# A change to a kernel

A Trainium2 kernel in raw Bass. Each change is traced through the code before it is run; then its result is given, and at the end why.

## The inputs

From the reference program:

~~~python
D_MODEL = 1024
BATCH = 1
SEQ = 256
DEPTH = 2
N_MIXERS = 2
CONV_WIDTH = 3
ATTN_GROUPS = ((128, 1), (512, 4), (2048, 16))
N_GROUPS = len(ATTN_GROUPS)
HEADS_PER_GROUP = 5
HEAD_DIM = 64
ATTN_WIDTH = N_GROUPS * HEADS_PER_GROUP * HEAD_DIM
ROPE_THETA = 10000.0
D_FF = 2816
N_EXPERTS = 8
TOP_K = 2
D_FF_EXPERT = 2816
RMS_EPS = 1e-6
N_EVEN = (DEPTH + 1) // 2
N_ODD = DEPTH // 2
GRID_W = 64
NA_HEADS = 4
SW_HEADS = 6
SW_KV_HEADS = 2
AX_HEADS = 6
AX_KV_HEADS = 2
MIX_WIDTH = (NA_HEADS + SW_HEADS + AX_HEADS) * HEAD_DIM
NA_WIN_ROWS = 8
NA_WIN_COLS = 16
SW_RADIUS = 128
BLOCK = 128
T5_BUCKETS = 32
T5_MAX_DIST = 128
FFN_HIDDEN = ((8 * D_MODEL + 3 * 256 - 1) // (3 * 256)) * 256
IN_SPLITS = (NA_HEADS * HEAD_DIM, NA_HEADS * HEAD_DIM, NA_HEADS * HEAD_DIM,
             SW_HEADS * HEAD_DIM, SW_KV_HEADS * HEAD_DIM, SW_KV_HEADS * HEAD_DIM,
             AX_HEADS * HEAD_DIM, AX_KV_HEADS * HEAD_DIM, AX_KV_HEADS * HEAD_DIM)
IN_WIDTH = sum(IN_SPLITS)
def setup_inputs(seed=0):
    out = dict(first_inputs(seed))
    for name, value in second_inputs(seed + 1).items():
        if name != "x":
            out[name + "_2"] = value
    return out
def setup_inputs(seed=0):
    import zlib
    import numpy as np
    out = dict(_drawn_inputs(seed))
    spreads = {}
    factors = {'g_attn_2': 8.0,
     'rpb_na_2': 5.952,
     'sink_sw_2': 8.0,
     't5_table_2': 7.857,
     'gq_ax_2': 8.0,
     'gk_ax_2': 8.0,
     'g_group_2': 8.0,
     'g_ffn_2': 8.0,
     'g_final_2': 5.45}
    for name, (base, spread) in spreads.items():
        noise = np.random.default_rng([zlib.crc32(name.encode()), seed]).standard_normal(out[name].shape)
        drawn = base * np.exp(spread * noise) if base else spread * noise
        out[name] = __import__('jax').numpy.asarray(drawn.astype(out[name].dtype))
    for name, factor in factors.items():
        out[name] = (out[name] * factor).astype(out[name].dtype)
    return out
~~~

## The kernel

This version passes the check below. Parts that the changes do not touch are left out, as marked.

~~~python
import math
from contextlib import ExitStack
import concourse.bass as bass
import numpy as np
from concourse import mybir
F32 = mybir.dt.float32
F32R = mybir.dt.float32r
I32 = mybir.dt.int32
U32 = mybir.dt.uint32
ALU = mybir.AluOpType
ACT = mybir.ActivationFunctionType
AXX = mybir.AxisListType.X
P = 128
S = 256
T = S // P
D = 1024
DC = D // P
F = 2816
FW = 256
STEPS = F // FW
FK = FW // P
E = 8
# ... lines 23 to 34 left out
REL = 2 * S - 1
UNIT = 1024
R = 11
H = 3
AHEAD = H
KR = 96
# ... lines 41 to 69 stand in the diff
        order += [(m, False, k, third) for k in range(DC) for third in range(2)]
        order += [(m, True, k, 2) for k in range(DC)]
    return order
MOD_ORDER = mod_order()
MOD_IN_CONV = MOD_GATE + MOD_COLS
MOD_OVER_FFN = 4 + (STEPS - 1) * STEP_UNITS - 2 * FK
# ... lines 76 to 112 left out
def build(nc, g, out, ctx):
    def sb(name, shape, dt=F32):
        return ctx.enter_context(nc.sbuf_tensor(name, shape, dt))
    def sem(name):
        return ctx.enter_context(nc.semaphore(name))
    x = sb("x_tokens", [P, T, D])
    xn = sb("x_normed", [P, T, D])
    hTh = sb("hT_high", [P, 10, S], F32R)
    hTl = sb("hT_low", [P, 10, S], F32R)
    table = sb("table", [P, C_W])
    cols = sb("cols", [P, V_ROWS])
# ... lines 124 to 131 stand in the diff
    mod_in = sb("mod_in", [P, MOD_SLOTS, MOD_W])
    raw = sb("raw_units", [P, R, UNIT])
    whi = sb("units_high", [P, H, UNIT], F32R)
    wlo = sb("units_low", [P, H, UNIT], F32R)
    small = sb("small", [P, 128])
    xstat = sb("head_stats", [P, 3, T, H2])
# ... lines 138 to 161 left out
    macc = ex("moe_sum", [P, T, D])
    yh = ex("y_high", [P, D], F32R)
    yl = ex("y_low", [P, D], F32R)
    hot = ex("gather_hot", [P, T, P])
    hotT = ex("scatter_hot", [P, S], F32R)
# ... lines 167 to 169 left out
    now = ex("rank_gate_now", [P, 2, T])
# ... lines 171 to 176 left out
    ps = ctx.enter_context(nc.psum_tensor("ps", [P, 8, 512], F32))
# ... lines 178 to 181 left out
    class Flow:
        def __init__(self, k):
            self.raw_in = [sem(f"raw_in{k}_{i}") for i in range(R)]
            self.hi = sem(f"unit_high{k}")
            self.lo = sem(f"unit_split{k}")
            self.used = sem(f"unit_used{k}")
            self.silu = sem(f"silu_done{k}")
            self.act = sem(f"act_done{k}")
            self.tr = sem(f"actT_in_psum{k}")
            self.ath = sem(f"actT_high{k}")
            self.atl = sem(f"actT_split{k}")
    fa, fb = Flow("A"), Flow("B")
# ... lines 194 to 201 left out
    s_min = [sem(f"mod_in{i}") for i in range(MOD_SLOTS)]
# ... lines 203 to 206 left out
    s_xn, s_htp, s_hth, s_htl = sem("xn_ready"), sem("hT_in_psum"), sem("hT_high_done"), sem("hT_split")
# ... lines 208 to 221 left out
    s_hb, s_hbe = sem("h_back_in_psum"), sem("h_tokens_ready")
    s_lg, s_le, s_lex, s_msk, s_rk, s_flag = (sem(n) for n in (
        "logits_in_psum", "top2_gap", "top2_exp", "route_masks", "ranks_in_psum", "passes_ready"))
# ... lines 225 to 231 stand in the diff
        v = kp(w)
        return lambda n: (v[:, 2 * (n % 4):2 * (n % 4) + 2, (n // 4) * width:(n // 4 + 1) * width], 2, width)
    def rows_source(w, rows=P):
        v = w.rearrange("(k p) n -> p k n", p=rows)
        return lambda n: (v[:, n, :], 1, D)
    def issue_unit(eng, f, n0, k, it, src, rows=P):
        n = n0 + k
        base = n - R + 1
        if not (isinstance(it, int) and base <= 0):
            eng.wait_ge(f.lo, base + FFN_UNITS * it)
        slot = raw[:rows, n % R, :]
        for dst, s in src(slot):
            eng.dma_start(dst, s).then_inc(f.raw_in[n % R], 16)
    def simple(sv, a, width):
        def put(slot):
            return [(slot[:, 0:a * width].rearrange("p (a n) -> p a n", a=a), sv)]
        return put
    def slot_table(kinds):
        seen, outv = [0] * R, []
        for n, loads in enumerate(kinds):
            seen[n % R] += 16 * loads
# ... lines 253 to 274 stand in the diff
        if not isinstance(it, int) or n >= H:
            eng.wait_ge(f.used, n - H + 1 + FFN_UNITS * it)
        eng.activation(whi[:rows, n % H, 0:width], raw[:rows, n % R, 0:width], ACT.Copy).then_inc(f.hi, 1)
    def split_low(eng, f, n, it=0, rows=P, width=UNIT):
        eng.wait_ge(f.hi, n + 1 + FFN_UNITS * it)
        eng.tensor_tensor(wlo[:rows, n % H, 0:width], raw[:rows, n % R, 0:width],
                          whi[:rows, n % H, 0:width].bitcast(F32), ALU.subtract).then_inc(f.lo, 1)
    def product(pe, dst, ah, al, bh, bl, start, stop, **kw):
# ... lines 283 to 292 stand in the diff
                    return [(v[:, :, 0, :], gv[:, 2 * u:2 * u + 2, j * FW:(j + 1) * FW]),
# ... lines 294 to 301 stand in the diff
        if m < 4:
            w, b = g["mod_w"][m // 2, m % 2], g["mod_b"][m // 2, m % 2:m % 2 + 1]
        else:
            l, s = (m - 4) // 2, (m - 4) % 2
            w = g["w_mod_2"][l][:, s * 3 * D:(s + 1) * 3 * D]
            b = g["b_mod_2"][l:l + 1, s * 3 * D:(s + 1) * 3 * D]
# ... lines 308 to 313 left out
    def _(sp):
        sp.dma_start(table[:, :], g["c_table"]).then_inc(s_table, 16)
        mod_at, gain_gone = [0], []
        def mods(n):
            for q in range(mod_at[0], mod_at[0] + n):
                m, _, k, third = MOD_ORDER[q]
                w = mod_source(m)[0]
                if q >= MOD_SLOTS:
                    sp.wait_ge(s_mused, q - MOD_SLOTS + 1)
                if q >= MOD_BEFORE_SECOND and q % MOD_SLOTS == 0 and not gain_gone:
                    sp.wait_ge(s_fgu, 1)
                    gain_gone.append(q)
                sp.dma_start(mod_in[:, q % MOD_SLOTS, :], w[k * P:(k + 1) * P, third * MOD_W:(third + 1) * MOD_W])\
                    .then_inc(s_min[q % MOD_SLOTS], 16)
            mod_at[0] += n
        def phase(f, n0, count, src, it=0, rows=P, between=0):
            for k in range(count):
                issue_unit(sp, f, n0, k, it, src(k), rows)
                mods(spread(between, min(count, MOD_OVER_FFN), k))
# ... lines 333 to 335 left out
        def rows_of(w, rows=P):
# ... lines 337 to 339 left out
        sp.dma_start(x[:, :, :], g["x"].rearrange("b (t p) d -> p (b t) d", p=P)).then_inc(s_x, 16)
        phase(fa, N_CONV_IN, 24, blocks(g["conv_w_in"][0], 512), between=MOD_IN_CONV)
        phase(fa, N_CONV_OUT, 8, rows_of(g["conv_w_out"][0]))
        phase(fa, N_FFN0, FFN_UNITS, ffn_source(g["ffn_w_gate"][0], g["ffn_w_up"][0], g["ffn_w_down"][0]),
              between=MOD_GATE + MOD_COLS)
        phase(fa, N_QKV1, 24, blocks(g["attn_w_qkv"][0], 480), between=MOD_GATE + MOD_COLS)
        phase(fa, N_WO1, W1 // KR, rows_of(g["attn_w_o"][0], KR), rows=KR)
        mods(MOD_GATE + MOD_COLS)
# ... lines 348 to 365 stand in the diff
        for l in range(2):
            n0 = l * LAYER_UNITS
            phase(fb, n0 + N_IN2, 16, lambda k: blocks(g["w_in_2"][l], 512)(4 * ORDER_IN2[k // 4] + k % 4),
                  between=MOD_GATE)
            phase(fb, n0 + N_WO2, 8, rows_of(g["w_o_2"][l]))
            mods(MOD_COLS)
            phase(fb, n0 + N_FFN2, FFN_UNITS,
                  ffn_source(g["w_gu_2"][l][:, 0:F], g["w_gu_2"][l][:, F:2 * F], g["w_down_2"][l]),
                  between=MOD_GATE + (MOD_COLS if l == 0 else 0))
        sp.wait_ge(s_mused, len(MOD_ORDER))
        sp.dma_start(mod_in[:, 0, :], g["g_final_2"].partition_broadcast(P)).then_inc(s_fg, 16)
        sp.wait_ge(s_res, 9)
        sp.dma_start(out.rearrange("b (t p) d -> p (b t) d", p=P), x[:, :, :]).then_inc(s_store, 16)
        sp.wait_ge(s_store, 16)
    @block.gpsimd
    def _(pool):
        pool.memset(vecs, 0.0).then_inc(s_vz, 1)
        pool.wait_ge(s_vz, 1)
        rows = [(V_NORM, 32, g["norm_g"].rearrange("a b (k p) -> (a b k) p", p=P)),
# ... lines 385 to 392 left out
        for m in range(8):
# ... lines 394 to 396 left out
            pool.memset(mod_acc[:, 0:2 * D], 0.0).then_inc(s_az, 1)
            pool.wait_ge(s_az, m + 1)
            pool.dma_start(mod_acc[0:1, 0:2 * D], bias[:, 0:2 * D]).then_inc(s_bias, 16)
            if m:
                pool.wait_ge(s_gred, m)
            pool.memset(mod_acc[:, 2 * D:3 * D], 0.0).then_inc(s_gz, 1)
            pool.wait_ge(s_gz, m + 1)
            pool.dma_start(mod_acc[0:1, 2 * D:3 * D], bias[:, 2 * D:3 * D]).then_inc(s_gbias, 16)
# ... lines 405 to 410 left out
    HT = lambda s: 8 * s
# ... lines 412 to 432 left out
    def _(pe):
# ... lines 434 to 442 left out
        def sum_cols(m):
            pe.wait_ge(s_mused, mods_done(m, False))
            if m == 0:
                pe.wait_ge(s_cols, 1)
            for c in range(2 * DC):
                last = pe.matmul(ps[:, 7, c:c + 1], mod_acc[:, c * P:(c + 1) * P], ones[:, 0:1], start=True, stop=True)
            last.then_inc(s_mred, 1)
# ... lines 450 to 466 left out
        def conv_in():
            for n in range(24):
# ... lines 469 to 476 left out
                for ci in range(4):
                    bank = 2 * (nb % 2) + ci // 2
# ... lines 479 to 499 left out
        def project_in(f, n0, nblocks, width, s, q0):
            for b in range(nblocks):
# ... lines 502 to 504 left out
                for kpair in range(4):
# ... lines 506 to 517 left out
                    last.then_inc(f.used, 1)
# ... lines 519 to 547 left out
        def attention(a):
# ... lines 549 to 552 left out
            width = QKV2 if second else QKV1
            for i in range(n + 2):
                if i < n:
                    qc, qh, kc, kh, _ = heads[i]
# ... lines 557 to 587 left out
        def y_transposes(a):
# ... lines 589 to 591 left out
            for pair in range(chunks // 2):
                if pair >= 4:
                    pe.wait_ge(s_yTl, 2 * YT0[a] + 2)
                for i in range(2):
                    c = 2 * pair + i
                    for t in range(T):
# ... lines 598 to 618 stand in the diff
                                last = product(pe, ps[:, 4 + t, :],
                                               hTh[:, k, t * P:(t + 1) * P], hTl[:, k, t * P:(t + 1) * P],
                                               whi[:, n % H, kk * 512:(kk + 1) * 512],
# ... lines 622 to 657 stand in the diff
        conv_in()
        pe.wait_ge(s_htl, HT(1))
        sum_gate(0)
# ... lines 661 to 668 stand in the diff
        pe.wait_ge(s_htl, HT(3))
        sum_gate(2)
        sum_cols(3)
# ... lines 672 to 676 left out
        pe.wait_ge(s_htl, HT(4))
# ... lines 678 to 696 left out
        pe.matmul(ps[:, 6, 2 * E:3 * E], ones, m0, start=True, stop=False)
        pe.matmul(ps[:, 6, 2 * E:3 * E], ones, m1, start=False, stop=True).then_inc(s_rk, 1)
        def gather(value):
            pe.wait_ge(s_hot, value)
            for c in range(DC):
                for t in range(T):
# ... lines 703 to 751 stand in the diff
            sum_gate(s)
            pe.wait_ge(s_mga, s + 1)
            qk_transposes(1 + l)
            attention(1 + l)
            y_transposes(1 + l)
# ... lines 757 to 764 stand in the diff
        def link(ins):
            chain[0] += 1
# ... lines 767 to 782 left out
        def mod_gate(m):
# ... lines 784 to 786 left out
            ac.activation(gate_bc[:, :], ps[:, 4:6, :].rearrange("p a b -> p (a b)"), ACT.Copy).then_inc(s_mga, 1)
        def hT_high(s):
            ac.wait_ge(s_mcol, s + 1)
            for c in range(DC):
                ac.wait_ge(s_htp, 4 * s + c // 2 + 1)
                ac.activation(hTh[:, c, :], ps[:, 4 + c // 2, (c % 2) * S:(c % 2 + 1) * S], ACT.Identity,
                              scale=mod_ab[:, s % 2, 0, c:c + 1], bias=mod_ab[:, s % 2, 1, c:c + 1])\
                    .then_inc(s_hth, 1)
# ... lines 795 to 818 stand in the diff
            n, i0 = len(head_list(second)), HEADS_BEFORE[a]
            for i in range(n + 1):
                if i >= 1:
# ... lines 822 to 826 left out
                    ac.activation(probT[:, j % 2, :, :].rearrange("p a b -> p (a b)")[:, 0:w],
                                  ps[:, 6 + j % 2, 0:w], ACT.Copy).then_inc(s_pte, 1)
# ... lines 829 to 842 left out
        def bias_load(a, i):
            l = a - 1
            slot = i % 2
# ... lines 846 to 849 left out
            if i < 4:
                for t in range(T):
                    for r2 in range(2):
# ... lines 853 to 855 left out
                        ac.dma_start(dst, src).then_inc(s_bin[slot], 16)
            else:
                for t in range(T):
                    src = bass.AP(tensor=scratch.tensor, offset=(i - 4) * REL + P * t, ap=[[1, P], [1, S]])
                    ac.dma_start(masks[:, 1 + slot, t, :], src).then_inc(s_bin[slot], 16)
        YP0 = YT0
        def yT_high(a):
            w = KR if a == 0 else P
            chunks = W1 // KR if a == 0 else DC
            for c in range(chunks):
                ac.wait_ge(s_yTp, YP0[a] + c // 2 + 1)
                src = ps[0:w, 4 + (c // 2) % 4, (c % 2) * S:(c % 2 + 1) * S]
                if a == 0:
                    ac.activation(hTh[0:w, c, :], src, ACT.Copy).then_inc(s_yTh, 1)
                else:
                    gcol = V_GG + 8 * (a - 1) + c
                    ac.activation(hTh[0:w, c, :], src, ACT.Copy, scale=cols[:, gcol:gcol + 1]).then_inc(s_yTh, 1)
        ac.dma_start(rwf[:, :, :], g["router_w"][0].rearrange("(k p) e -> p k e", p=P)).then_inc(s_rw, 16)
        ac.wait_ge(s_rw, 16)
        ac.activation(rwh[:, :, :], rwf[:, :, :], ACT.Copy).then_inc(s_rwh, 1)
# ... lines 876 to 882 left out
        for nb in range(6):
# ... lines 884 to 886 left out
            if nb < 4:
                ac.wait_ge(fa.used, N_CONV_IN + 4 * nb + 4)
                for i in range(2):
                    dst = (bT, cT)[nb // 2][:, (nb % 2) * 1024 + i * 512:(nb % 2) * 1024 + (i + 1) * 512]
                    ac.activation(dst, ps[:, 2 * (nb % 2) + i, :], ACT.Copy).then_inc(s_cva, 1)
# ... lines 892 to 894 left out
        ac.wait_ge(fa.used, N_CONV_OUT)
        ac.activation(hTh[:, 0:DC, :].rearrange("p a b -> p (a b)"), cT, ACT.Copy).then_inc(s_cy, 1)
# ... lines 897 to 899 left out
        swiglu(fa, N_FFN0, 0, T, skip=AHEAD, hooks={STEPS: lambda: mod_gate(1)})
# ... lines 901 to 904 left out
        for b in range(6):
# ... lines 906 to 908 left out
            ac.wait_ge(fa.used, N_QKV1 + 4 * b + 4)
            ac.activation(qkv[:, b * 480:(b + 1) * 480], ps[:, 2 * (b % 2), 0:480], ACT.Copy).then_inc(s_qa, 1)
        mod_gate(2)
        for pair in range(8):
# ... lines 913 to 917 left out
            else:
                ac.activation(qkT[:, 2 * pair, :], src[:, 0:S], ACT.Copy)
                ac.activation(qkT[0:HD, 2 * pair + 1, :], src[0:HD, S:2 * S], ACT.Copy).then_inc(s_qte, 1)
# ... lines 921 to 934 left out
        def xe_high(v):
            ac.wait_ge(s_gat, v)
            ac.activation(hTh[:, 0:DC, 0:P], ps[:, 2:4, :].rearrange("p a (c s) -> p (a c) s", c=4), ACT.Copy)\
# ... lines 938 to 963 stand in the diff
            highs(fb, n0 + N_IN2, 0, AHEAD)
            hT_high(s)
# ... lines 966 to 969 left out
            for b in range(4):
# ... lines 971 to 973 left out
                ac.wait_ge(fb.used, n0 + N_IN2 + 4 * b + 4)
                c = ORDER_IN2[b]
                ac.activation(qkv[:, c * 512:(c + 1) * 512], ps[:, 2 * (b % 2), :], ACT.Copy).then_inc(s_qa, 1)
            mod_gate(s)
            for pair in range(7):
                ac.wait_ge(s_qtp, TRANS_BEFORE[1 + l] + pair + 1)
                ac.activation(qkT[:, 2 * pair:2 * pair + 2, :].rearrange("p a b -> p (a b)"),
                              ps[:, 4 + pair % 4, :], ACT.Copy).then_inc(s_qte, 1)
# ... lines 982 to 991 left out
    def _(ve):
# ... lines 993 to 1021 left out
        link(ve.scalar_tensor_tensor(out=sin_a, in0=rope_k[:, :, :], scalar=-c1, in1=cos_a, op0=ALU.mult, op1=ALU.add))
        link(ve.scalar_tensor_tensor(out=sin_a, in0=rope_k[:, :, :], scalar=-c2, in1=sin_a, op0=ALU.mult, op1=ALU.add))
        link(ve.scalar_tensor_tensor(out=sin_a, in0=rope_k[:, :, :], scalar=-c3, in1=sin_a, op0=ALU.mult, op1=ALU.add))
# ... lines 1025 to 1030 left out
        def mods(n):
            for q in range(mod_at[0], mod_at[0] + n):
                m, gate, k, third = MOD_ORDER[q]
# ... lines 1034 to 1037 left out
                ve.wait_ge(s_min[q % MOD_SLOTS], 16 * (q // MOD_SLOTS + 1))
                if k >= 1:
                    ve.wait_ge(s_mused, q if gate else q - 1)
# ... lines 1041 to 1083 left out
        def hT_low(s, whole=None):
            for pair in range(DC // 2):
# ... lines 1086 to 1093 left out
                for c in (2 * pair, 2 * pair + 1):
                    src = whole[:, c, :] if whole is not None else act[:, c % 2, :]
                    last = ve.tensor_tensor(hTl[:, c, :], src, hTh[:, c, :].bitcast(F32), ALU.subtract)
                    last.then_inc(s_htl, 1)
                ve.wait_ge(s_htl, 8 * s + 2 * pair + 2)
# ... lines 1099 to 1124 stand in the diff
            letters = "abc"[:len(shape) - 1]
            kw = {k: v for k, v in zip(letters, shape[1:])}
            tmp = [xn[:, :, :].rearrange("p a b -> p (a b)")[:, i * 512:i * 512 + n]
# ... lines 1128 to 1132 left out
            ve.tensor_tensor(view_a, tmp[0], tmp[1], ALU.subtract).then_inc(dch, 1)
# ... lines 1134 to 1143 left out
        def attention(a, extra=lambda i: None):
# ... lines 1145 to 1147 left out
            for i in range(n + 1):
                if i < n:
                    slot = i % 2
                    if second and i < 10:
                        BIN[slot][0] += 64 if i < 4 else 32
                        ve.wait_ge(s_bin[slot], BIN[slot][0])
# ... lines 1154 to 1182 left out
        def yT_low(a):
            w = KR if a == 0 else P
            chunks = W1 // KR if a == 0 else DC
            for pair in range(chunks // 2):
                ve.wait_ge(s_yTh, 2 * YT0[a] + 2 * pair + 2)
                for c in (2 * pair, 2 * pair + 1):
                    src = ps[0:w, 4 + pair % 4, (c % 2) * S:(c % 2 + 1) * S]
                    hi = hTh[0:w, c, :].bitcast(F32)
                    if a == 0:
                        ve.tensor_tensor(hTl[0:w, c, :], src, hi, ALU.subtract).then_inc(s_yTl, 1)
                    else:
                        gcol = V_GG + 8 * (a - 1) + c
                        ve.scalar_tensor_tensor(out=hTl[0:w, c, :], in0=src, scalar=cols[:, gcol:gcol + 1], in1=hi,
                                                op0=ALU.mult, op1=ALU.subtract).then_inc(s_yTl, 1)
# ... lines 1197 to 1199 left out
        ve.tensor_tensor(rwl[:, :, :], rwf[:, :, :], rwh[:, :, :].bitcast(F32), ALU.subtract).then_inc(s_rws, 1)
# ... lines 1201 to 1245 left out
        ve.tensor_tensor(hTl[:, 0:DC, :], cT, hTh[:, 0:DC, :].bitcast(F32), ALU.subtract).then_inc(s_cyT, 1)
        lows(fa, N_CONV_OUT, AHEAD, 8)
        ve.wait_ge(fa.used, N_FFN0)
# ... lines 1249 to 1253 left out
        swiglu(fa, N_FFN0, 0, T, skip=AHEAD, between=MOD_GATE + MOD_COLS)
        ve.wait_ge(fa.used, N_QKV1)
# ... lines 1256 to 1263 left out
        for b in range(6):
# ... lines 1265 to 1268 left out
            ve.wait_ge(fa.used, N_QKV1 + 4 * b + 4)
# ... lines 1270 to 1285 left out
        sm = xstat[:, 1, :, 0:H1].rearrange("p t (g h) -> p t g h", g=3)
# ... lines 1287 to 1314 left out
        yT_low(0)
        lows(fa, N_WO1, AHEAD, W1 // KR, KR)
        ve.wait_ge(fa.used, N_MOE)
# ... lines 1318 to 1327 stand in the diff
        i8 = table[:, C_I8:C_I8 + E]
        for t in range(T):
            link(ve.max(rt[:, 2, t, :], rt[:, 1, t, :]))
# ... lines 1331 to 1347 left out
        link(ve.scalar_tensor_tensor(out=rank[:, :, 0:E], in0=ps[:, 6, 0:T * E].rearrange("p (t e) -> p t e", t=T),
                                     scalar=1000.0, in1=rt[:, 0, :, :], op0=ALU.add, op1=ALU.mult))
# ... lines 1350 to 1352 left out
        link(ve.reduce_max(small[0:1, 10:11], ps[0:1, 6, 2 * E:3 * E], AXX))
        ve.tensor_scalar(flag[0:1, 0:1], small[0:1, 10:11], P + 0.5, None, ALU.is_gt).then_inc(s_flag, 1)
        for t in range(T):
            last = ve.tensor_scalar(hot[:, t, :], table[:, C_IO:C_IO + P], rank[:, t, 0:1], None, ALU.is_equal)
        last.then_inc(s_hot, 1)
        def xe_low(v):
# ... lines 1359 to 1374 stand in the diff
                ve.wait_ge(s_now, it + 1)
                for t in range(T):
# ... lines 1377 to 1401 stand in the diff
        for l in range(2):
            n0 = l * LAYER_UNITS
# ... lines 1404 to 1437 left out
            for b in range(4):
# ... lines 1439 to 1442 left out
                ve.wait_ge(fb.used, n0 + N_IN2 + 4 * b + 4)
# ... lines 1444 to 1513 left out
~~~

## The check

Each version is built for the chip and then run in the instruction-level simulator with its race detector on. The run must end, and the outputs must be finite and agree with the reference within bounds. A version can fail by a data race, a semaphore race, a deadlock, NaN or inf, wrong values, a read of memory that it has not written, or a refusal by the build. The simulator fills memory that was never written with NaN and refuses most reads of bytes that still belong to an earlier tile.

## Change 1, to the kernel above

~~~diff
--- before.py
+++ after.py
@@ -41,29 +41,46 @@
 STEP_UNITS = 4 + FK
 FFN_UNITS = STEPS * STEP_UNITS
 MOD_W = 1024
-MOD_SLOTS = 4
+MOD_SLOTS = 3
 MOD_COLS, MOD_GATE = 2 * DC, DC
 N_CONV_IN, N_CONV_OUT = 0, 24
 N_FFN0 = 32
 N_QKV1 = N_FFN0 + FFN_UNITS
 N_WO1 = N_QKV1 + 24
 N_MOE = N_WO1 + W1 // KR
-assert N_MOE % R == 0 and N_MOE % H == 0 and FFN_UNITS % R == 0 and FFN_UNITS % H == 0
+N_NEXT = N_MOE - 2 * FK
+assert FFN_UNITS % R == 0 and FFN_UNITS % H == 0
 N_IN2, N_WO2, N_FFN2 = 0, 16, 24
 LAYER_UNITS = N_FFN2 + FFN_UNITS
 V_NORM, V_C, V_CONV, V_GA, V_GF, V_GG, V_ROWS = 0, 32, 48, 72, 88, 104, 120
 C_ID, C_ONE, C_LT, C_IO, C_I8, C_FREQ, C_COS, C_SIN = 0, 128, 256, 384, 512, 520, 552, 616
 C_W = 680
-def ffn_order():
-    order = []
-    for j in range(STEPS + 2):
-        if j < STEPS:
-            order += [("gu", j, u) for u in range(4)]
-        if j >= 2:
-            order += [("down", j - 2, u) for u in range(FK)]
-    return order
-ORDER = ffn_order()
-POS = {key: k for k, key in enumerate(ORDER)}
+class Plan:
+    def __init__(self, steps, gate_up, since):
+        self.steps, self.gate_up, self.since, self.order = steps, gate_up, since, []
+        for j in steps:
+            if self.gu(j):
+                self.order += [("gu", j, u) for u in range(4)]
+            if self.down(j):
+                self.order += [("down", j - 2, u) for u in range(FK)]
+        self.pos = {key: k for k, key in enumerate(self.order)}
+    def gu(self, j):
+        return self.gate_up and j < STEPS
+    def turn(self, j):
+        return self.since <= j - 1 < STEPS
+    def down(self, j):
+        return self.since <= j - 2
+    def units(self, j):
+        return [k for k, (kind, i, _) in enumerate(self.order) if i == (j if kind == "gu" else j - 2)]
+    def loads(self):
+        return [2 if key[0] == "gu" else 1 for key in self.order]
+WHOLE = Plan(range(STEPS + 2), True, 0)
+FIRST = Plan(range(STEPS), True, 0)
+NEXT = Plan(range(STEPS), True, -2)
+LAST = Plan(range(2), False, -2)
+def act_slot(i):
+    i %= STEPS
+    return 2 if i == STEPS - 1 else i % 2
 def mod_order():
     order = []
     for m in range(8):
@@ -124,8 +141,8 @@
     silu_c = sb("silu_c", [P, 16])
     gu_silu = sb("gu_silu", [P, T, FW])
     act = sb("act", [P, T, FW])
-    aTh = sb("aT_high", [P, 2, FK, S], F32R)
-    aTl = sb("aT_low", [P, 2, FK, S], F32R)
+    aTh = sb("aT_high", [P, 3, FK, S], F32R)
+    aTl = sb("aT_low", [P, 3, FK, S], F32R)
     gate_bc = sb("gate_bc", [P, D])
     mod_ab = sb("mod_ab", [P, 2, 2, DC])
     mod_acc = sb("mod_acc", [P, 3 * D])
@@ -225,7 +242,6 @@
     s_hot, s_gat, s_xeh, s_xel = sem("gather_hot_ready"), sem("gathered"), sem("xe_high"), sem("xe_split")
     s_hTp, s_hTe = sem("hotT_in_psum"), sem("hotT_out")
     s_yh, s_yl, s_scat, s_macc = sem("y_high_done"), sem("y_split"), sem("scattered"), sem("moe_added")
-    s_mz = sem("moe_zeroed")
     s_store = sem("stored")
     kp = lambda w: w.rearrange("(k p) n -> p k n", p=P)
     def blocks_source(w, width):
@@ -253,22 +269,19 @@
             outv.append(seen[n % R])
         return outv, seen
     loads_a = [1] * N_MOE
-    for k, key in enumerate(ORDER):
-        if key[0] == "gu":
-            loads_a[N_FFN0 + k] = 2
-    in_a, seen_a = slot_table(loads_a)
-    moe_loads, moe_seen = slot_table([2 if key[0] == "gu" else 1 for key in ORDER])
+    loads_a[N_FFN0:N_FFN0 + FFN_UNITS] = WHOLE.loads()
+    in_a, seen_a = slot_table(loads_a + FIRST.loads() + NEXT.loads())
+    _, next_seen = slot_table([0] * (N_NEXT % R) + NEXT.loads())
     loads_b = []
     for _ in range(2):
-        loads_b += [1] * N_FFN2 + [2 if key[0] == "gu" else 1 for key in ORDER]
+        loads_b += [1] * N_FFN2 + WHOLE.loads()
     in_b, _ = slot_table(loads_b)
     def arrived(f, n, it):
         if f is fb:
             return f.raw_in[n % R], in_b[n]
-        if n < N_MOE:
+        if isinstance(it, int) and it == 0:
             return f.raw_in[n % R], in_a[n]
-        k = n - N_MOE
-        return f.raw_in[k % R], seen_a[k % R] + moe_loads[k] + it * moe_seen[k % R]
+        return f.raw_in[n % R], in_a[n + FFN_UNITS] - next_seen[n % R] + next_seen[n % R] * it
     def split_high(eng, f, n, it=0, rows=P, width=UNIT):
         sm, v = arrived(f, n, it)
         eng.wait_ge(sm, v)
@@ -283,10 +296,10 @@
         pe.matmul(dst, ah, bh, start=start, stop=False, **kw)
         pe.matmul(dst, ah, bl, start=False, stop=False, **kw)
         return pe.matmul(dst, al, bh, start=False, stop=stop, **kw)
-    def ffn_source(wg, wu, wd):
+    def ffn_source(wg, wu, wd, before=None, plan=WHOLE):
         gv, uv = kp(wg), kp(wu)
         def src(k):
-            kind, j, u = ORDER[k]
+            kind, j, u = plan.order[k]
             if kind == "gu":
                 def put(slot):
                     v = slot.rearrange("p (a b n) -> p a b n", a=2, b=2)
@@ -294,8 +307,8 @@
                             (v[:, :, 1, :], uv[:, 2 * u:2 * u + 2, j * FW:(j + 1) * FW])]
             else:
                 def put(slot):
-                    r0 = (j * FK + u) * P
-                    return [(slot[:, :], wd[r0:r0 + P, :])]
+                    r0 = (j % STEPS * FK + u) * P
+                    return [(slot[:, :], (before if j < 0 else wd)[r0:r0 + P, :])]
             return put
         return src
     def mod_source(m):
@@ -348,18 +361,22 @@
         wg = g["moe_w_gate"].rearrange("o e d f -> (o e d) f")
         wu = g["moe_w_up"].rearrange("o e d f -> (o e d) f")
         wd = g["moe_w_down"].rearrange("o e f d -> (o e f) d")
-        def experts_pass(it, e):
-            phase(fa, N_MOE, FFN_UNITS,
-                  ffn_source(wg[bass.ds(e * D, D), :], wu[bass.ds(e * D, D), :], wd[bass.ds(e * F, F), :]), it)
-        with sp.Fori(0, E) as it:
-            experts_pass(it, it)
+        def expert_units(plan, n0, it, e, prev):
+            phase(fa, n0, len(plan.order),
+                  ffn_source(wg[bass.ds(e * D, D), :], wu[bass.ds(e * D, D), :], wd[bass.ds(e * F, F), :],
+                             wd[bass.ds(prev * F, F), :], plan), it)
+        expert_units(FIRST, N_MOE, 0, 0, 0)
+        with sp.Fori(1, E) as it:
+            expert_units(NEXT, N_NEXT, it, it, it - 1)
         sp.wait_ge(s_flag, 1)
         more = sp.value_load(flag[0:1, 0:1], min_val=0, max_val=1)
         with sp.If(more > 0):
-            with sp.Fori(E, 2 * E) as it:
-                experts_pass(it, it - E)
+            expert_units(NEXT, N_NEXT, E, 0, E - 1)
+            with sp.Fori(E + 1, 2 * E) as it:
+                expert_units(NEXT, N_NEXT, it, it - E, it - E - 1)
         with sp.Else():
             sp.nop()
+        expert_units(LAST, N_NEXT, E + E * more, 0, E - 1)
         sp.wait_ge(s_mused, MOD_BEFORE_SECOND)
         sp.wait_ge(fa.lo, N_MOE + E * FFN_UNITS + E * FFN_UNITS * more)
         sp.dma_start(mod_in[:, 0, :], g["final_g"].partition_broadcast(P)).then_inc(s_fg, 16)
@@ -598,21 +615,20 @@
                         at = i * S + t * P
                         last = pe.transpose(ps[0:w, 4 + pair % 4, at:at + P], xn[:, t, c * w:(c + 1) * w], ident)
                 last.then_inc(s_yTp, 1)
-        def swiglu(f, n0, step0, tiles, it=0, first=(), hooks=None, gate=None):
+        def swiglu(f, n0, step0, tiles, plan=WHOLE, it=0, first=(), hooks={}, gate=None, ht=None):
             units, steps = FFN_UNITS * it, STEPS * it
-            for j in range(STEPS + 2):
-                if j < STEPS:
+            for j in plan.steps:
+                if plan.gu(j):
                     if j == 0:
                         for sm, v in first:
                             pe.wait_ge(sm, v)
                     else:
                         pe.wait_ge(f.act, step0 + j + steps)
                     for u in range(4):
-                        n = n0 + POS["gu", j, u]
+                        n = n0 + plan.pos["gu", j, u]
                         pe.wait_ge(f.lo, n + 1 + units)
-                        if j == 0 and first:
-                            if hooks is None:
-                                pe.wait_ge(s_htl, max(4, 2 * u + 2) + first_ht)
+                        if j == 0 and ht is not None:
+                            pe.wait_ge(s_htl, max(4, 2 * u + 2) + ht)
                         for t in range(tiles):
                             for kk in range(2):
                                 k = 2 * u + kk
@@ -622,36 +638,35 @@
                                                wlo[:, n % H, kk * 512:(kk + 1) * 512],
                                                start=k == 0, stop=k == DC - 1)
                         last.then_inc(f.used, 1)
-                if hooks is not None and ("before_T", j) in hooks:
-                    hooks["before_T", j]()
-                if 1 <= j <= STEPS:
+                if plan.turn(j):
                     i = j - 1
                     pe.wait_ge(f.act, step0 + i + 1 + steps)
-                    if not (isinstance(it, int) and step0 + i == 0):
+                    if not (isinstance(it, int) and step0 + i + steps == 0):
                         pe.wait_ge(f.atl, step0 + i + steps)
                     for t in range(tiles):
                         for kk in range(FK):
                             at = kk * S + t * P
                             last = pe.transpose(ps[:, 6, at:at + P], act[:, t, kk * P:(kk + 1) * P], ident)
                     last.then_inc(f.tr, 1)
-                if hooks is not None and ("after_T", j) in hooks:
-                    hooks["after_T", j]()
+                if j in hooks:
+                    hooks[j]()
                 if j == STEPS and gate is not None:
                     sum_gate(gate)
-                if j >= 2:
+                if plan.down(j):
                     i = j - 2
                     pe.wait_ge(f.atl, step0 + i + 1 + steps)
                     for kk in range(FK):
-                        n = n0 + POS["down", i, kk]
+                        n = n0 + plan.pos["down", i, kk]
                         pe.wait_ge(f.lo, n + 1 + units)
                         for t in range(tiles):
                             for half in range(2):
                                 last = product(pe, ps[:, 2 * t + half, :],
-                                               aTh[:, i % 2, kk, t * P:(t + 1) * P],
-                                               aTl[:, i % 2, kk, t * P:(t + 1) * P],
+                                               aTh[:, act_slot(i), kk, t * P:(t + 1) * P],
+                                               aTl[:, act_slot(i), kk, t * P:(t + 1) * P],
                                                whi[:, n % H, half * 512:(half + 1) * 512],
                                                wlo[:, n % H, half * 512:(half + 1) * 512],
-                                               start=i == 0 and kk == 0, stop=i == STEPS - 1 and kk == FK - 1)
+                                               start=i == 0 and kk == 0,
+                                               stop=i % STEPS == STEPS - 1 and kk == FK - 1)
                         last.then_inc(f.used, 1)
         sum_cols(0)
         normed_T(0)
@@ -661,8 +676,7 @@
         project_out(fa, N_CONV_OUT, DC, P, lambda k: (s_cyT, 1))
         sum_cols(1)
         normed_T(1)
-        first_ht = HT(1)
-        swiglu(fa, N_FFN0, 0, T, first=[(s_htl, HT(1) + 4)], gate=1)
+        swiglu(fa, N_FFN0, 0, T, ht=HT(1), gate=1)
         sum_cols(2)
         normed_T(2)
         project_in(fa, N_QKV1, 6, 480, 2, 0)
@@ -703,49 +717,58 @@
                     last = pe.matmul(ps[:, 2 + c // 4, (c % 4) * P:(c % 4 + 1) * P], xn[:, t, c * P:(c + 1) * P],
                                      hot[:, t, :], start=t == 0, stop=t == T - 1)
             last.then_inc(s_gat, 1)
-        def scatter(t, yl_value, macc_value):
-            if t == 0:
-                pe.wait_ge(s_yl, yl_value)
-                pe.wait_ge(s_hTe, yl_value)
-            pe.wait_ge(s_macc, macc_value)
+        def scatter(t, bank):
             for half in range(2):
-                pe.matmul(ps[:, 2 + half, :], hotT[:, t * P:(t + 1) * P], yh[:, half * 512:(half + 1) * 512],
+                pe.matmul(ps[:, bank + half, :], hotT[:, t * P:(t + 1) * P], yh[:, half * 512:(half + 1) * 512],
                           start=True, stop=False)
-                last = pe.matmul(ps[:, 2 + half, :], hotT[:, t * P:(t + 1) * P],
+                last = pe.matmul(ps[:, bank + half, :], hotT[:, t * P:(t + 1) * P],
                                  yl[:, half * 512:(half + 1) * 512], start=False, stop=True)
             last.then_inc(s_scat, 1)
         pe.wait_ge(s_hbe, 2)
         gather(1)
         pe.wait_ge(s_mga, 4)
-        def expert(it):
-            def scat0():
-                scatter(0, it + 1, 1 + 2 * it)
-            def scat1():
-                scatter(1, it + 1, 2 + 2 * it)
+        def expert(it, plan, n0):
+            before = plan is NEXT
+            def outputs_split():
+                pe.wait_ge(s_yl, it)
+                pe.wait_ge(s_hTe, it)
+            def scatter_0():
+                scatter(0, 2)
+            def scatter_1():
+                pe.wait_ge(s_macc, 2 * it)
+                scatter(1, 2)
             def hot_T():
                 for t in range(T):
                     last = pe.transpose(ps[:, 7, t * P:(t + 1) * P], hot[:, t, :], ident)
                 last.then_inc(s_hTp, 1)
-            swiglu(fa, N_MOE, STEPS, 1, it, first=[(s_xel, it + 1), (fa.act, STEPS + STEPS * it)],
-                   hooks={("after_T", 1): scat0, ("after_T", 2): scat1, ("after_T", 3): hot_T,
-                          ("before_T", STEPS): lambda: gather(it + 2)})
-        with pe.Fori(0, E) as it:
-            expert(it)
+            hooks = {2: outputs_split, 3: scatter_0, 4: scatter_1} if before else {}
+            hooks[5] = hot_T
+            hooks[STEPS - 2] = lambda: gather(it + 2)
+            swiglu(fa, n0, STEPS, 1, plan, it, first=[(s_xel, it + 1), (fa.act, STEPS + STEPS * it)], hooks=hooks)
+        expert(0, FIRST, N_MOE)
+        with pe.Fori(1, E) as it:
+            expert(it, NEXT, N_NEXT)
         pe.wait_ge(s_flag, 1)
         more = pe.value_load(flag[0:1, 0:1], min_val=0, max_val=1)
         with pe.If(more > 0):
             with pe.Fori(E, 2 * E) as it:
-                expert(it)
+                expert(it, NEXT, N_NEXT)
         with pe.Else():
             pe.nop()
         done = E + E * more
+        swiglu(fa, N_NEXT, STEPS, 1, LAST, done)
+        sum_cols(4)
         pe.wait_ge(s_xel, done + 1)
-        scatter(0, done + 1, 1 + 2 * done)
-        scatter(1, done + 1, 2 + 2 * done)
+        pe.wait_ge(fa.act, STEPS + STEPS * done)
+        pe.wait_ge(s_yl, done)
+        pe.wait_ge(s_hTe, done)
+        scatter(0, 2)
+        scatter(1, 4)
         for l in range(2):
             n0 = l * LAYER_UNITS
             s = 4 + 2 * l
-            sum_cols(s)
+            if l:
+                sum_cols(s)
             normed_T(s)
             project_in(fb, n0 + N_IN2, 4, 512, s, 6 + 4 * l)
             pe.wait_ge(s_htl, HT(s + 1))
@@ -757,8 +780,7 @@
             project_out(fb, n0 + N_WO2, DC, P, lambda k: (s_yTl, 2 * YT0[1 + l] + k + 1))
             sum_cols(s + 1)
             normed_T(s + 1)
-            first_ht = HT(s + 1)
-            swiglu(fb, n0 + N_FFN2, l * STEPS, T, first=[(s_htl, HT(s + 1) + 4)], gate=s + 1)
+            swiglu(fb, n0 + N_FFN2, l * STEPS, T, ht=HT(s + 1), gate=s + 1)
     @block.scalar
     def _(ac):
         chain = [0]
@@ -795,24 +817,25 @@
         def highs(f, n0, a, b, rows=P, width=UNIT):
             for k in range(a, b):
                 split_high(ac, f, n0 + k, 0, rows, width)
-        def swiglu(f, n0, step0, tiles, it=0, skip=0, hooks=None):
-            for j in range(STEPS + 2):
-                ks = [POS[key] for key in ORDER if (key[0] == "gu" and key[1] == j) or (key[0] == "down" and key[1] == j - 2)]
-                for k in ks:
+        def swiglu(f, n0, step0, tiles, plan=WHOLE, it=0, skip=0, hooks={}):
+            for j in plan.steps:
+                for i, k in enumerate(plan.units(j)):
                     if k >= skip:
                         split_high(ac, f, n0 + k, it)
-                if j < STEPS:
-                    ac.wait_ge(f.used, n0 + POS["gu", j, 3] + 1 + FFN_UNITS * it)
-                    if not (isinstance(it, int) and step0 + j == 0):
+                    if (j, i) in hooks:
+                        hooks[j, i]()
+                if plan.gu(j):
+                    ac.wait_ge(f.used, n0 + plan.pos["gu", j, 3] + 1 + FFN_UNITS * it)
+                    if not (isinstance(it, int) and step0 + j + STEPS * it == 0):
                         ac.wait_ge(f.act, step0 + j + STEPS * it)
                     ac.activation(gu_silu[:, 0:tiles, :], ps[:, 4:4 + tiles, 0:FW], ACT.Silu).then_inc(f.silu, 1)
-                if 1 <= j <= STEPS:
+                if plan.turn(j):
                     i = j - 1
                     ac.wait_ge(f.tr, step0 + i + 1 + STEPS * it)
-                    ac.activation(aTh[:, i % 2, :, 0:tiles * P],
+                    ac.activation(aTh[:, act_slot(i), :, 0:tiles * P],
                                   ps[:, 6, :].rearrange("p (k s) -> p k s", k=FK)[:, :, 0:tiles * P], ACT.Copy)\
                         .then_inc(f.ath, 1)
-                if hooks is not None and j in hooks:
+                if j in hooks:
                     hooks[j]()
         def attention(a):
             second = a > 0
@@ -938,26 +961,36 @@
                 .then_inc(s_xeh, 1)
         ac.wait_ge(s_lg, 1)
         xe_high(1)
-        ac.wait_ge(s_mz, 1)
-        def expert(it):
+        def y_high(it):
+            ac.wait_ge(fa.used, N_NEXT + NEXT.pos["down", -1, FK - 1] + 1 + FFN_UNITS * it)
+            ac.activation(yh[:, :], ps[:, 0:2, :].rearrange("p a b -> p (a b)"), ACT.Copy).then_inc(s_yh, 1)
+        def expert(it, plan, n0):
             def hotT_out():
                 ac.wait_ge(s_hTp, it + 1)
+                if plan is NEXT:
+                    ac.wait_ge(s_scat, 2 * it)
                 ac.activation(hotT[:, :], ps[:, 7, 0:S], ACT.Copy).then_inc(s_hTe, 1)
             def gathered():
+                ac.wait_ge(fa.used, n0 + plan.pos["gu", STEPS - 1, 3] + 1 + FFN_UNITS * it)
                 xe_high(it + 2)
-            swiglu(fa, N_MOE, STEPS, 1, it, hooks={3: hotT_out, STEPS: gathered})
-            ac.wait_ge(fa.used, N_MOE + FFN_UNITS + FFN_UNITS * it)
-            ac.wait_ge(s_scat, 2 + 2 * it)
-            ac.activation(yh[:, :], ps[:, 0:2, :].rearrange("p a b -> p (a b)"), ACT.Copy).then_inc(s_yh, 1)
-        with ac.Fori(0, E) as it:
-            expert(it)
+            hooks = {(2, 1): lambda: y_high(it)} if plan is NEXT else {}
+            hooks[5] = hotT_out
+            hooks[STEPS - 1, 4 + FK - 1] = gathered
+            swiglu(fa, n0, STEPS, 1, plan, it, hooks=hooks)
+        expert(0, FIRST, N_MOE)
+        with ac.Fori(1, E) as it:
+            expert(it, NEXT, N_NEXT)
         ac.wait_ge(s_flag, 1)
         more = ac.value_load(flag[0:1, 0:1], min_val=0, max_val=1)
         with ac.If(more > 0):
             with ac.Fori(E, 2 * E) as it:
-                expert(it)
+                expert(it, NEXT, N_NEXT)
         with ac.Else():
             ac.nop()
+        done = E + E * more
+        swiglu(fa, N_NEXT, STEPS, 1, LAST, done)
+        ac.wait_ge(fa.used, N_MOE + FFN_UNITS * done)
+        ac.activation(yh[:, :], ps[:, 0:2, :].rearrange("p a b -> p (a b)"), ACT.Copy).then_inc(s_yh, 1)
         for l in range(2):
             n0 = l * LAYER_UNITS
             s = 4 + 2 * l
@@ -1099,26 +1132,27 @@
         def lows(f, n0, a, b, rows=P, width=UNIT):
             for k in range(a, b):
                 split_low(ve, f, n0 + k, 0, rows, width)
-        def swiglu(f, n0, step0, tiles, it=0, skip=0, hooks=None, between=0):
-            for j in range(STEPS + 2):
-                ks = [POS[key] for key in ORDER if (key[0] == "gu" and key[1] == j) or (key[0] == "down" and key[1] == j - 2)]
-                for k in ks:
+        def swiglu(f, n0, step0, tiles, plan=WHOLE, it=0, skip=0, hooks={}, between=0):
+            for j in plan.steps:
+                for i, k in enumerate(plan.units(j)):
                     if k >= skip:
                         split_low(ve, f, n0 + k, it)
                     mods(spread(between, MOD_OVER_FFN, k))
-                if j < STEPS:
+                    if (j, i) in hooks:
+                        hooks[j, i]()
+                if plan.gu(j):
                     ve.wait_ge(f.silu, step0 + j + 1 + STEPS * it)
-                    if not (isinstance(it, int) and step0 + j == 0):
+                    if not (isinstance(it, int) and step0 + j + STEPS * it == 0):
                         ve.wait_ge(f.tr, step0 + j + STEPS * it)
                     ve.tensor_tensor(act[:, 0:tiles, :], gu_silu[:, 0:tiles, :], ps[:, 4:4 + tiles, FW:2 * FW],
                                      ALU.mult).then_inc(f.act, 1)
-                if 1 <= j <= STEPS:
+                if plan.turn(j):
                     i = j - 1
                     ve.wait_ge(f.ath, step0 + i + 1 + STEPS * it)
-                    ve.tensor_tensor(aTl[:, i % 2, :, 0:tiles * P],
+                    ve.tensor_tensor(aTl[:, act_slot(i), :, 0:tiles * P],
                                      ps[:, 6, :].rearrange("p (k s) -> p k s", k=FK)[:, :, 0:tiles * P],
-                                     aTh[:, i % 2, :, 0:tiles * P].bitcast(F32), ALU.subtract).then_inc(f.atl, 1)
-                if hooks is not None and j in hooks:
+                                     aTh[:, act_slot(i), :, 0:tiles * P].bitcast(F32), ALU.subtract).then_inc(f.atl, 1)
+                if j in hooks:
                     hooks[j]()
         def rotate(view_a, view_b, cs, sn, shape):
             n = int(np.prod(shape[1:]))
@@ -1318,10 +1352,6 @@
         residual(2, from_banks)
         norm(3)
         ve.memset(macc[:, :, :], 0.0).then_inc(s_macc, 1)
-        ve.memset(yh[:, :].bitcast(F32), 0.0)
-        ve.memset(yl[:, :].bitcast(F32), 0.0).then_inc(s_yl, 1)
-        ve.memset(hotT[:, :].bitcast(F32), 0.0).then_inc(s_hTe, 1)
-        ve.memset(now[:, :, :], 0.0).then_inc(s_mz, 1)
         hT_low(3, hf)
         ve.wait_ge(s_lg, 1)
         link(ve.tensor_copy(rt[:, 1, :, :], ps[:, 7, 0:T * E].rearrange("p (t e) -> p t e", t=T)))
@@ -1359,16 +1389,20 @@
             ve.wait_ge(s_xeh, v)
             ve.tensor_tensor(hTl[:, 0:DC, 0:P], ps[:, 2:4, :].rearrange("p a (c s) -> p (a c) s", c=4),
                              hTh[:, 0:DC, 0:P].bitcast(F32), ALU.subtract).then_inc(s_xel, 1)
-        def add_scattered(t, value):
+        def add_scattered(t, bank, value):
             ve.wait_ge(s_scat, value)
-            ve.scalar_tensor_tensor(out=macc[:, t, :], in0=ps[:, 2:4, :].rearrange("p a b -> p (a b)"),
+            ve.scalar_tensor_tensor(out=macc[:, t, :], in0=ps[:, bank:bank + 2, :].rearrange("p a b -> p (a b)"),
                                     scalar=now[:, 1, t:t + 1], in1=macc[:, t, :], op0=ALU.mult, op1=ALU.add)\
                 .then_inc(s_macc, 1)
+        def y_low(value):
+            ve.wait_ge(s_yh, value)
+            ve.tensor_tensor(yl[:, :], ps[:, 0:2, :].rearrange("p a b -> p (a b)"), yh[:, :].bitcast(F32),
+                             ALU.subtract).then_inc(s_yl, 1)
         xe_low(1)
-        def expert(it):
+        def expert(it, plan, n0):
             def next_hot():
                 ve.wait_ge(s_hTp, it + 1)
-                ve.wait_ge(s_macc, 3 + 2 * it)
+                ve.wait_ge(s_macc, 1 + 2 * it)
                 ve.tensor_copy(now[:, 1, :], gts[:, :, bass.ds(it, 1)].rearrange("p t o -> p (t o)"))
                 ve.tensor_copy(now[:, 0, :], rank[:, :, bass.ds(it + 1, 1)].rearrange("p t o -> p (t o)"))\
                     .then_inc(s_now, 1)
@@ -1377,25 +1411,30 @@
                     last = ve.tensor_scalar(hot[:, t, :], table[:, C_IO:C_IO + P], now[:, 0, t:t + 1], None,
                                             ALU.is_equal)
                 last.then_inc(s_hot, 1)
-            swiglu(fa, N_MOE, STEPS, 1, it,
-                   hooks={1: lambda: add_scattered(0, 1 + 2 * it), 2: lambda: add_scattered(1, 2 + 2 * it),
-                          3: next_hot, STEPS: lambda: xe_low(it + 2)})
-            ve.wait_ge(s_yh, it + 1)
-            ve.tensor_tensor(yl[:, :], ps[:, 0:2, :].rearrange("p a b -> p (a b)"), yh[:, :].bitcast(F32),
-                             ALU.subtract).then_inc(s_yl, 1)
-        with ve.Fori(0, E) as it:
-            expert(it)
+            hooks = {}
+            if plan is NEXT:
+                hooks[2, 1] = lambda: y_low(it)
+                hooks[3] = lambda: add_scattered(0, 2, 2 * it - 1)
+                hooks[4] = lambda: add_scattered(1, 2, 2 * it)
+            hooks[5] = next_hot
+            hooks[STEPS - 1, 4 + FK - 1] = lambda: xe_low(it + 2)
+            swiglu(fa, n0, STEPS, 1, plan, it, hooks=hooks)
+        expert(0, FIRST, N_MOE)
+        with ve.Fori(1, E) as it:
+            expert(it, NEXT, N_NEXT)
         ve.wait_ge(s_flag, 1)
         more = ve.value_load(flag[0:1, 0:1], min_val=0, max_val=1)
         with ve.If(more > 0):
             with ve.Fori(E, 2 * E) as it:
-                expert(it)
+                expert(it, NEXT, N_NEXT)
         with ve.Else():
             ve.nop()
         done = E + E * more
-        add_scattered(0, 1 + 2 * done)
-        add_scattered(1, 2 + 2 * done)
-        ve.wait_ge(s_macc, 3 + 2 * done)
+        swiglu(fa, N_NEXT, STEPS, 1, LAST, done)
+        y_low(done)
+        add_scattered(0, 2, 2 * done - 1)
+        add_scattered(1, 4, 2 * done)
+        ve.wait_ge(s_macc, 1 + 2 * done)
         residual(3, lambda t: macc[:, t, :])
         final_norm(1).then_inc(s_fgu, 1)
         ve.wait_ge(s_fgu, 1)
~~~

### Trace

1. Hunks in order.
 - Constants: `MOD_SLOTS` 4 to 3, `N_NEXT = N_MOE - 2 * FK`, and `Plan` with WHOLE, FIRST, NEXT, LAST replacing `ORDER`/`POS`; `act_slot`.
 - Buffers: `aTh`, `aTl` go from 2 to 3 slots.
 - `s_mz` goes. `loads_a`, `in_a`, `next_seen` and `arrived` are recomputed.
 - `ffn_source` takes a plan and the previous expert's `wd`.
 - sp: one FIRST pass, a loop over NEXT, an optional NEXT set, then LAST.
 - PE: `swiglu` follows plans; scatter takes a bank; hooks move to j = 2, 3, 4, 5, 9; after LAST, `sum_cols(4)` and scatters to banks 2-3 and 4-5.
 - ACT: hooks by (j, i); `y_high` reads banks 0-1; LAST and a final `yh`.
 - DVE: memsets of `yh`, `yl`, `hotT`, `now` go; `y_low` and `add_scattered` are re-counted; LAST.

2. Numbers. STEPS = 11, FK = 2, FFN_UNITS = 66. `hTh` holds 10 chunks and W1 = 960, so N_QKV1 = 98, N_WO1 = 122, N_MOE = 132, N_NEXT = 128. FIRST has 44 gate/up units and 18 down units (steps 0 to 8): 62, numbered 132..193. NEXT has 11 × 6 = 66, starting at 128 + 66 = 194 for it = 1. After it = 7 the next number is 656. LAST has 4 units, 656..659, ending at 132 + 8·66 = 660. The numbering has no gap, and 66 is a multiple of both R and H, so static slot numbers stay right.

3. Space: each of `aTh`/`aTl` grows by FK·S·4 = 2048 bytes, 4096 together; `mod_in` shrinks by 1024·4 = 4096. The net is zero.

4. Does the third activation slot avoid overwriting a live one? `act_slot` gives step 9 slot 1, step 10 slot 2, step 0 slot 0. At NEXT j=0, PE transposes step -1 and then uses slot 1 (step -2); at j=1 it transposes step 0, then reads slot 2 (step -1). ACT writes slot 1 for step 1 only after `f.tr` of j=2, which follows both downs on PE, and the Trainium skill's TensorE page says matmuls complete in program order. Slot 0 was last read by step 8 at j=10 of the previous pass.

5. Step counts: with it=1, j=0, PE waits `f.act` for 11 - 1 + 1 + 11 = 22, which is 11 from layer 0 plus 11 from FIRST. The `f.atl` wait for down(-2) is 11 - 2 + 1 + 11 = 21, and FIRST's ten turns give 11 + 10 = 21. These match.

6. Are banks 0-1 read before step 0's down overwrites them with `start=i == 0`? ACT's `y_high` at (2, 1) waits for `fa.used` past down(-1, 1), which PE reaches at j=1. DVE's `y_low` follows `s_yh`. PE's hook at j=2, `pe.wait_ge(s_yl, it)`, stands ahead of down(0). PE's gate/up units 2 and 3 of j=2 need lows that come after these hooks, but the hooks need only j=1 of PE, so no cycle forms.

7. Scatter, it=1: `s_macc` is 1 from the memset, `add_scattered(0, 2, 1)` makes 2, scatter_1 waits 2, the second add makes 3, and `next_hot` waits 1 + 2 = 3. In FIRST, `next_hot` waits 1. `hotT_out` waits `s_scat` 2·it = 2 before rewriting `hotT`. `yh` is rewritten only after a later `fa.used`, hence after the scatters that read it. The removed zero memsets leave no early reader, as FIRST has no scatter; `now` is written by `next_hot` before its use.

8. Gather at j=9 writes banks 2-3 after `s_hot` it + 2, which follows both scatter adds through `next_hot`. ACT's `gathered` waits for the last gate/up unit of j=10 before it changes `hTh`, and the next pass waits `s_xel` it + 1. That holds for it = 0 and 1.

9. Load counts in the loop. `arrived` gives FIRST `in_a[n]`. For it=1, index n + 66 = 194 + k falls on NEXT's entry k in `loads_a + FIRST.loads() + NEXT.loads()`, of length 132 + 62 + 66 = 260. `next_seen` is shifted by 128 % 11 = 7 entries of zero, so its slots match. For it=2 it adds one `next_seen`. All NEXT passes agree.

10. Does the same formula suit LAST? ACT calls `swiglu(fa, N_NEXT, STEPS, 1, LAST, done)`, whose first `split_high` has n = 128 and it = `E + E * more`, which is not a Python int. So it waits on `raw_in[7]` for `in_a[194] - next_seen[7] + next_seen[7] * done`. Entry 194 is NEXT's unit k=0. NEXT's order begins with ("gu", 0, 0), which counts two loads, 32. LAST's unit k=0 is ("down", -2, 0), for which `put` returns one pair, so `issue_unit` starts one DMA and adds 16.

11. With real numbers: slot 7 of NEXT holds k = 0, 11, 22, 33, 44, 55, with loads 2, 1, 1, 2, 2, 2, so `next_seen[7]` = 160. Let B be the count of slot 7 before unit 194. After seven NEXT passes it is B + 7·160. LAST's unit 656 adds 16: B + 1136. The wait asks for (B + 32) - 160 + 160·8 = B + 1152. It is short by 16. With `more` = 1, done = 16 and fifteen NEXT passes have run: the same shortage.

12. Could something else raise `raw_in[7]` of flow A? LAST has only four units, in slots 7, 8, 9 and 10, each loaded once; no later `phase` uses `fa`, and layer two uses `fb`'s own semaphores. Slots 8, 9 and 10 are short likewise, because k = 1, 2, 3 of NEXT are gate/up too. Nothing arrives.

13. Consequence: ACT stops in LAST before `f.hi`; DVE waits `f.hi`; PE waits `f.lo` for unit 656; sp waits `fa.lo` at `N_MOE + E * FFN_UNITS + ...`.

14. Remaining places: the three `mod_in` slots reuse through `s_mused`, `q - MOD_SLOTS + 1`, with `s_min` sized by the constant; the DVE mods inside conv and some waits there are left out. The final scatters use different bank pairs, and bank 4 has no LAST gate/up product.

15. Weighing: the loop hand-overs close with `s_yl`, `s_macc` and `s_xel`, and no earlier race or bad read shows in the printed lines. The LAST wait is unmeetable on every schedule, so a run that stops with the engines waiting is forecast.

Verdict before the run: it deadlocks (chance of passing: 3 in 100).

### Result

The version deadlocked.

~~~text
DeadlockException: Deadlock detected!
simulate(): machine quiescent with 19 timeline(s) still parked — deadlock:
  The program has branches, so an instruction said to be still to come may never run.
  Core 0: ACT is stuck at I-17868 (FusedRegOps, just before kernel.py:290): raw_inA_7 (Sem107) is 1520 and must be >= 1536. SP I-1344 (DMACopy, kernel.py:260) would have added 16, but SP has gone past it and it hasn't run.
  Core 0: PL is stuck at I-2800 (Memset, kernel.py:414): mod_cols_in_psum (Sem171) is 4 an
~~~

## Trying a fix

Steps 10 and 11 found it: ACT's line has `raw_inA_7` at 1520, needing 1536; step 11's B is 384. LAST must ask 16 less. Additionally, `LAST.turn(1)` is true, so PE would await `f.act` 12 + 11·`done` of 11 + 11·`done`; turns must end with `gate_up`.

~~~diff
--- before.py
+++ after.py
@@ -68,5 +68,5 @@
         return self.gate_up and j < STEPS
     def turn(self, j):
-        return self.since <= j - 1 < STEPS
+        return self.since <= j - 1 < (STEPS if self.gate_up else 0)
     def down(self, j):
         return self.since <= j - 2
@@ -283,7 +283,7 @@
             return f.raw_in[n % R], in_a[n]
         return f.raw_in[n % R], in_a[n + FFN_UNITS] - next_seen[n % R] + next_seen[n % R] * it
-    def split_high(eng, f, n, it=0, rows=P, width=UNIT):
+    def split_high(eng, f, n, it=0, rows=P, width=UNIT, less=0):
         sm, v = arrived(f, n, it)
-        eng.wait_ge(sm, v)
+        eng.wait_ge(sm, v - less)
         if not isinstance(it, int) or n >= H:
             eng.wait_ge(f.used, n - H + 1 + FFN_UNITS * it)
@@ -822,5 +822,5 @@
                 for i, k in enumerate(plan.units(j)):
                     if k >= skip:
-                        split_high(ac, f, n0 + k, it)
+                        split_high(ac, f, n0 + k, it, less=16 if plan is LAST else 0)
                     if (j, i) in hooks:
                         hooks[j, i]()
~~~

LAST's four units sit in slots 7 to 10, one load each where NEXT has two, so 16 less is their exact count. With `turn(1)` false, PE, ACT and DVE turn only step -1 in LAST. WHOLE, FIRST and NEXT keep their turns and waits, and no buffer grows. The closing counts of `s_yh`, `s_scat` and `s_macc` agree; a later fault behind left-out lines is the remaining risk, so a pass is likelier than not. Chance of passing: 80 in 100.

The patched version passed the check.

The run confirms the two edits together: LAST completes, and so do the code behind it and the final scatters. It tested neither edit alone, and the patched version was not run on a chip. The patch cures both hangs, adds no order and keeps the whole change. The first run's count fits `more` = 0, so the `pe.If(more > 0)` passes stay unrun on these inputs. `arrived` could have taken the correction instead.

## Why change 1 failed

The rule comes from the code: a wait may ask for no more than the DMAs actually issued have added. `arrived` reads LAST's counts from the entries of NEXT, which has more loads in those places. Before the change every expert pass loaded all of `ORDER`, the list that sized `moe_loads`, so no pass could differ from its counts.

The second rule is the same for products: a turn may wait only for a step whose gate and up products are made. With `more` = 0, layer zero and the eight experts make 11 + 88 = 99, and LAST's second turn would wait for 100. Before the change each pass made and turned its own eleven steps.

A chip would be harmed by either: the increments are never issued, so the run would hang (not run).

The trace in hindsight. Steps 10 to 12 decided it, and they hold. One omission: step 5 checked the turn counts of FIRST and of NEXT's first pass only, and no step checked the turns of LAST, where `self.since <= j - 1 < STEPS` also holds at j = 1. The first run could not show it, since ACT stopped earlier; the patched version mends it as well. Step 14 rested partly on left-out waits and said so; the final scatters it weighed have now run and passed.

To carry over. When a loop's tail reuses the loop body's numbering, recompute each wait for the tail from the loads and steps that the tail itself issues: both the DMA count per slot and the turns of a half-empty step.
